# A change to a kernel

A Trainium2 kernel in raw Bass. Each change is traced through the code before it is run; then its result is given, and at the end why.

## The inputs

From the reference program:

~~~python
D_MODEL = 1024
BATCH = 1
SEQ = 256
DEPTH = 2
DEC_BATCH = 8
DEC_SEQ = 1
PAST_LEN = 2048
PAGE_SIZE = 128
N_HEADS = 8
HEAD_K = D_MODEL // N_HEADS
HEAD_V = D_MODEL // N_HEADS
CHUNK = 32
CONV_W = 3
D_FF = 7 * D_MODEL // 2
N_EXPERTS = 8
TOP_K = 2
N_EVEN = (DEPTH + 1) // 2
N_ODD = DEPTH // 2
EPS = 1e-6
kernel_name = "hgrn2_shortconv_moe_hybrid_step"
F32 = jnp.float32
_drawn_inputs = setup_inputs
def setup_inputs(seed: int = 0) -> dict:
    key = jax.random.key(seed)
    ks = jax.random.split(key, 20)
    n = lambda k, s, sc: jax.random.normal(k, s, F32) * sc
    D = D_MODEL
    return {
        "x_prompt": n(ks[0], (BATCH, SEQ, D), 1.0),
        "x_sample": n(ks[1], (DEC_BATCH, DEC_SEQ, D), 1.0),
        "state_hgrn": n(ks[2], (DEC_BATCH, N_EVEN, N_HEADS, HEAD_K, HEAD_V), 0.5),
        "state_conv": n(ks[3], (DEC_BATCH, N_ODD, CONV_W - 1, D), 1.0),
        "norm_mix": 1.0 + n(ks[4], (DEPTH, D), 0.02),
        "norm_ffn": 1.0 + n(ks[5], (DEPTH, D), 0.02),
        "norm_final": 1.0 + n(ks[6], (D,), 0.02),
        "hgrn_w_in": n(ks[7], (N_EVEN, D, 4 * D), D ** -0.5),
        "hgrn_lb": n(ks[8], (DEPTH + 1, D), 0.1),
        "hgrn_g_norm": 1.0 + n(ks[9], (N_EVEN, D), 0.02),
        "hgrn_w_out": n(ks[10], (N_EVEN, D, D), D ** -0.5),
        "conv_w_in": n(ks[11], (N_ODD, D, 3 * D), D ** -0.5),
        "conv_w": n(ks[12], (N_ODD, CONV_W, D), CONV_W ** -0.5),
        "conv_w_out": n(ks[13], (N_ODD, D, D), D ** -0.5),
        "ffn_w1": n(ks[14], (N_EVEN, D, D_FF), D ** -0.5),
        "ffn_w3": n(ks[15], (N_EVEN, D, D_FF), D ** -0.5),
        "ffn_w2": n(ks[16], (N_EVEN, D_FF, D), D_FF ** -0.5),
        "moe_router": n(ks[17], (N_ODD, D, N_EXPERTS), D ** -0.5),
        "moe_w1": n(ks[18], (N_ODD, N_EXPERTS, D, D_FF), D ** -0.5),
        "moe_w3": n(jax.random.fold_in(ks[19], 0), (N_ODD, N_EXPERTS, D, D_FF), D ** -0.5),
        "moe_w2": n(jax.random.fold_in(ks[19], 1), (N_ODD, N_EXPERTS, D_FF, D), D_FF ** -0.5),
    }
def setup_inputs(seed=0):
    import zlib
    import numpy as np
    out = dict(_drawn_inputs(seed))
    spreads = {}
    factors = {}
    for name, (base, spread) in spreads.items():
        noise = np.random.default_rng([zlib.crc32(name.encode()), seed]).standard_normal(out[name].shape)
        drawn = base * np.exp(spread * noise) if base else spread * noise
        out[name] = __import__('jax').numpy.asarray(drawn.astype(out[name].dtype))
    for name, factor in factors.items():
        out[name] = (out[name] * factor).astype(out[name].dtype)
    return out
~~~

## The kernel

This version passes the check below. Parts that the changes do not touch are left out, as marked.

~~~python
from contextlib import ExitStack
import concourse.bass as bass
from concourse import mybir
ALU = mybir.AluOpType
ACT = mybir.ActivationFunctionType
AX = mybir.AxisListType
F32 = mybir.dt.float32
F32R = mybir.dt.float32r
BF16 = mybir.dt.bfloat16
I32 = mybir.dt.int32
P = 128
EPS = 1e-6
# ... lines 13 to 17 left out
def build(nc, x_prompt, x_sample, state_hgrn, state_conv, norm_mix, norm_ffn, norm_final,
# ... lines 19 to 21 left out
    D = x_prompt.shape[2]
# ... lines 23 to 25 left out
    DT = D // P
# ... lines 27 to 33 left out
    FB = FF // FW
    E = moe_router.shape[2]
# ... lines 36 to 44 left out
    SLOTS = 3 * P
# ... lines 46 to 50 left out
    with ExitStack() as ctx:
# ... lines 52 to 76 left out
        before = keep("before", [P, P])
# ... lines 78 to 101 left out
        (xrows, vrows, brows), _ = region(
            R0, ("xrows", [P, TT, D], F32), ("vrows", [NV, P], F32), ("brows", [2 * B, D], F32))
# ... lines 104 to 128 left out
        (zeros,), o = region(R0 + 6 * size([P, 4, T], F32), ("zeros", [P, 2 * D], F32))
        assert o <= Z1
        UE = 2 + TP + 3 * B
        (zc, ue, yc, cg, cgr), o = region(
            R0, ("zc", [P, 2 * DT, T], F32), ("ue", [P, DT, UE], F32),
            ("yc", [P, DT, UE - 2], F32), ("cg", [P, DT, 2 + B], F32), ("cgr", [2 + B, D], F32))
        assert o <= N0
        conv_end = o
        (xr,), o = region(xh_at, ("xr", [P, TT, D], F32))
        assert o <= xh_at + 2 * size([P, DT, T], F32)
        (ybuf, gfin), o = region(xn_at, ("ybuf", [P, D], F32), ("gfin", [P, D], F32))
        assert o <= xh_at
        (xs, xgh, xgl, xg, hs, hx, hth, htl), o = region(
            R0, ("xs", [P, TT, D], F32), ("xgh", [P, DT, P], F32R), ("xgl", [P, DT, P], F32R),
            ("xg", [P, D], F32), ("hs", [P, FW], F32), ("hx", [P, FW], F32),
# ... lines 144 to 154 left out
        (gffn,), _ = region(W2_AT + 2 * size([P, PW], F32R), ("gffn", [P, D], F32))
        (back1, back2, yrows), _ = region(raw_at, ("back1", [P, TT, D], F32),
                                          ("back2", [P, TT, D], F32), ("yrows", [P, TT, D], F32))
        xg_rows = nc.dram_tensor("xg_rows", (E * SLOTS, D), F32).ap()
        y_rows = nc.dram_tensor("y_rows", (E * SLOTS, D), F32).ap()
        FILL = E * SLOTS // (FB - 1)
        assert FILL * (FB - 1) == E * SLOTS and FILL % (2 * P) == 0
# ... lines 162 to 167 left out
        def sem(name):
            if name not in sems:
                sems[name] = ctx.enter_context(nc.semaphore(name))
            return sems[name]
# ... lines 172 to 202 left out
        raw_loaded = [sem(f"raw_loaded{i}") for i in range(RAW)]
        hi_done, lo_done, used = sem("hi_done"), sem("lo_done"), sem("pieces_used")
        block = ctx.enter_context(nc.Block())
        def out_state(sp, h):
            sp.wait_ge(sem("state_new"), h + 1)
            sp.wait_ge(sem("state_read"), h + 1)
            sp.dma_start(hgrn_sample[:, 0, h].rearrange("b k v -> k b v"), st_of(h)
                         ).then_inc(sem(f"state_out{h % 4}"), 16)
        def jobs(eng, head, body):
            head(0, 0, 0)
            with eng.Fori(0, E - 1) as e:
                body(e, e, e * SLOTS, True)
            body(E - 1, E - 1, (E - 1) * SLOTS, False)
            more = eng.value_load(flag[0:1, NS:NS + 1], min_val=0, max_val=1)
            with eng.If(more > 0):
                count = eng.alloc_register("jobs_done")
                eng.reg_mov(count, E)
                with eng.Fori(1, 3) as c:
                    with eng.Fori(0, E) as e:
                        col = c * E + e
                        here = eng.value_load(flag[0:1, bass.ds(col, 1)], min_val=0, max_val=1)
                        with eng.If(here > 0):
                            k = eng.snap(count, min_val=E, max_val=3 * E)
                            head(k, e, e * SLOTS + c * P)
                            body(k, e, e * SLOTS + c * P, False)
                            eng.reg_add(count, count, 1)
                            eng.nop()
                        eng.end_ifs()
                        eng.nop()
            eng.end_ifs()
        @block.sync
        def _(sp):
            def chunk(n, src, slot=None):
                if slot is None:
                    slot = n % RAW
                if not isinstance(n, int) or n >= RAW:
                    sp.wait_ge(lo_done, n * 2 - (2 * RAW - 2))
                k, w = src.shape[1], src.shape[2]
                dst = raw[:, slot, :].rearrange("p (k w) -> p k w", k=k)
                sp.dma_start(dst, src).then_inc(raw_loaded[slot], 16)
            sp.dma_start(xrows[:, 0:BLK, :], x_prompt[0].rearrange("(b p) d -> p b d", p=P)
                         ).then_inc(sem("x_loaded"), 16)
            sp.dma_start(xrows[0:B, BLK, :], x_sample[:, 0, :]).then_inc(sem("x_loaded"), 16)
            for src, row in ((norm_mix, 0), (norm_ffn, 16), (norm_final, 32), (hgrn_lb, 40),
                             (hgrn_g_norm, 64), (conv_w[0], 72)):
                if len(src.shape) == 1:
                    v, n = src.rearrange("(a q) -> a q", q=P), 8
                else:
                    v, n = src.rearrange("r (a q) -> (r a) q", q=P), 8 * src.shape[0]
                sp.dma_start(vrows[row:row + n, :], v).then_inc(sem("small_loaded"), 16)
            sp.dma_start(brows[:, :], state_conv.rearrange("b o r d -> (b o r) d")
                         ).then_inc(sem("small_loaded"), 16)
            sp.dma_start(router[:, :, :], kp(moe_router[0])).then_inc(sem("small_loaded"), 16)
            for c in range(8):
                n = IN_ORDER[c]
                chunk(C_IN + c, kp(hgrn_w_in[0])[:, :, FW * n:FW * (n + 1)])
            for c in range(2):
                chunk(C_OUT + c, kp(hgrn_w_out[0])[:, :, FW * c:FW * (c + 1)])
            chunk(C_FFN, kp(ffn_w1[0])[:, :, 0:FW])
            def in_state(h):
                if h >= 4:
                    sp.wait_ge(sem(f"state_out{h % 4}"), 16)
                if h == 0:
                    sp.wait_ge(sem("q2_ready"), 2)
                if h == 2:
                    sp.wait_ge(sem("turned1"), 1)
                    sp.wait_ge(sem("padded"), 2)
                if h == 3:
                    sp.wait_ge(sem("o_mm"), 1)
                if h == 7:
                    sp.wait_ge(sem("d_mm"), 2 * BLK)
                sp.dma_start(st_of(h), state_hgrn[:, 0, h].rearrange("b k v -> k b v")
                             ).then_inc(sem(f"state_in{h % 4}"), 16)
            for h in range(4):
                in_state(h)
            out_state(sp, 0)
            for h in range(1, 4):
                out_state(sp, h)
                in_state(h + 3)
            in_state(7)
# ... lines 283 to 300 stand in the diff
                chunk(C_CIN + c, kp(conv_w_in[0])[:, :, FW * n:FW * (n + 1)])
            for c in range(2):
                chunk(C_COUT + c, kp(conv_w_out[0])[:, :, FW * c:FW * (c + 1)])
            def expert(w, e, k0, kn):
                tiles = w.shape[2] // P
                return w[0].rearrange("e (k p) n -> p (e k) n", p=P)[:, bass.ds(e * tiles + k0, kn), :]
            def rows_in(k, row):
                sp.wait_ge(sem("xg_turned"), k)
                sp.dma_start(xg[:, :], xg_rows[bass.ds(row, P), :]).then_inc(sem("xg_loaded"), 16)
            def head(k, e, row):
                n = k * JOB + C_MOE
                if not isinstance(k, int):
                    rows_in(k, row)
                chunk(n, expert(moe_w1, e, 0, DT)[:, :, 0:FW], 0)
                chunk(n + 1, expert(moe_w3, e, 0, DT)[:, :, 0:FW], 1)
            def body(k, e, row, ahead):
                n = k * JOB + C_MOE
                with sp.Fori(0, FB - 1) as i:
                    m = n + i * 3 + 2
                    cols = bass.ds(i * FW + FW, FW)
                    chunk(m, expert(moe_w1, e, 0, DT)[:, :, cols], 2)
                    chunk(m + 1, expert(moe_w3, e, 0, DT)[:, :, cols], 0)
                    chunk(m + 2, expert(moe_w2, e, i * 4, 4), 1)
                if ahead:
                    rows_in(k + 1, row + SLOTS)
                    chunk(n + (JOB - 1), expert(moe_w1, e + 1, 0, DT)[:, :, 0:FW], 2)
                    chunk(n + JOB, expert(moe_w3, e + 1, 0, DT)[:, :, 0:FW], 0)
                    chunk(n + (JOB + 1), expert(moe_w2, e, 4 * (FB - 1), 4), 1)
                else:
                    chunk(n + (JOB - 1), expert(moe_w2, e, 4 * (FB - 1), 4), 2)
                if not isinstance(k, int):
                    return
                sp.wait_ge(sem("flags"), 1)
            jobs(sp, head, body)
            for t in range(BLK):
                sp.wait_ge(sem(f"y_rows{t}"), 1)
                sp.dma_start(y_prompt[0, P * t:P * (t + 1), :], yrows[:, t, :]).then_inc(sem("stored"), 16)
            sp.wait_ge(sem(f"y_rows{BLK}"), 1)
            sp.dma_start(y_sample[:, 0, :], yrows[0:B, BLK, :]).then_inc(sem("stored"), 16)
            sp.wait_ge(sem("stored"), 16 * TT)
            for i in range(4):
                sp.wait_ge(sem(f"state_out{i}"), 32)
            sp.wait_ge(sem("prompt_state_out"), 32)
            sp.wait_ge(sem("conv_out"), 48)
        @block.gpsimd
        def _(pool):
            g = nc.gpsimd
            made = sem("pool_made")
            g.memset(ident[:, :], 0.0).then_inc(made, 1)
            g.memset(ones[:, :], 1.0).then_inc(made, 1)
            g.memset(causal[:, :], 1.0).then_inc(made, 1)
            g.memset(before[:, :], 1.0).then_inc(made, 1)
            g.memset(eps[:, :], EPS).then_inc(made, 1)
            g.iota(iota[:, :], [[1, P]], base=0, channel_multiplier=0,
                   allow_small_or_imprecise_dtypes=True).then_inc(made, 1)
            pool.wait_ge(made, 6)
            g.affine_select(out=ident[:, :], in_=ident[:, :], compare_op=ALU.not_equal, fill=1.0,
                            base=0, pattern=[[-1, P]], channel_multiplier=1).then_inc(made, 1)
            c3 = causal[:, :].rearrange("p (c t) -> p c t", t=CH)
            g.affine_select(out=causal[:, :], in_=causal[:, :], compare_op=ALU.is_ge, fill=0.0,
                            base=0, pattern=[[1, P]], channel_multiplier=-1).then_inc(made, 1)
            g.affine_select(out=before[:, :], in_=before[:, :], compare_op=ALU.is_gt, fill=0.0,
                            base=0, pattern=[[1, P]], channel_multiplier=-1).then_inc(made, 1)
            pool.wait_ge(made, 9)
            g.affine_select(out=c3, in_=c3, compare_op=ALU.is_ge, fill=0.0,
                            base=0, pattern=[[-CH, CPB], [0, CH]], channel_multiplier=1
                            ).then_inc(sem("consts"), 1)
            g.memset(pb[:, :, :], 0.0).then_inc(sem("pb_cleared"), 1)
            pool.wait_ge(sem("banded"), 1)
            pool.wait_ge(sem("kv_low"), 2)
            pool.wait_ge(sem("turned1"), 1)
            for u in range(2 * DT):
                h, j = u // 2, u % 2
                if u >= 2:
                    pool.wait_ge(sem("outer_mm"), u - 1)
                g.tensor_tensor(vbd[:, j, :, :],
                                vs[:, h, :].bitcast(F32).unsqueeze(1).to_broadcast([BR, 4, P]),
                                band[:, 4 * j:4 * j + 4].unsqueeze(2).to_broadcast([BR, 4, P]),
                                ALU.mult).then_inc(sem("vbd_ready"), 1)
# ... lines 380 to 385 stand in the diff
                pool.wait_ge(sem("xs_ready"), t + 1)
                for choice in range(2):
                    g.indirect_dma_start(
                        out=xg_rows[:, :],
                        out_offset=bass.IndirectOffsetOnAxis(ap=idx[0:rows[t], choice, t:t + 1], axis=0),
                        in_=xs[0:rows[t], t, :], in_offset=None).then_inc(sem("dispatched"), 16)
            pool.wait_ge(sem("dispatched"), 2 * TT * 16)
            g.dma_start(xg[:, :], xg_rows[0:P, :]).then_inc(sem("first_rows_loaded"), 16)
            pool.wait_ge(sem("all_stored"), 1)
            for t in range(TT):
                for choice, dst in ((0, back1), (1, back2)):
                    g.indirect_dma_start(
                        out=dst[0:rows[t], t, :], out_offset=None, in_=y_rows[:, :],
                        in_offset=bass.IndirectOffsetOnAxis(ap=idx[0:rows[t], choice, t:t + 1], axis=0)
                        ).then_inc(sem(f"returned{t}"), 16)
        @block.scalar
        def _(act):
            a = nc.scalar
            emitted = [0]
            def hi(p, slot, half, buf):
                n3 = (p // 2) // RAW + 1 if isinstance(p, int) else None
                if n3 is not None:
                    act.wait_ge(raw_loaded[slot], 16 * n3)
                    if p >= SPLIT:
                        act.wait_ge(used, p - SPLIT + 1)
                a.activation(whi[:, buf, :], raw[:, slot, PW * half:PW * (half + 1)],
                             ACT.Copy).then_inc(hi_done, 1)
            def split_to(p):
                while emitted[0] < p:
                    q = emitted[0]
                    hi(q, (q // 2) % RAW, q % 2, q % SPLIT)
                    emitted[0] += 1
            def step(p):
                split_to(p + 1 + AHEAD)
                act.wait_ge(used, p + 1)
            def squares(which, j):
                act.wait_ge(sem("x_ready_" + which), j + 1)
                a.activation(squares_of(which)[0][:, 4 * j:4 * j + 4, :], xT[:, 4 * j:4 * j + 4, :], ACT.Square
                             ).then_inc(sem("sq_" + which), 1)
            def high_half(which, j):
                act.wait_ge(sem("xn_" + which), 4 * j + 4)
                a.activation(xh[:, 4 * j:4 * j + 4, :], xn[:, 4 * j:4 * j + 4, :], ACT.Copy
                             ).then_inc(sem("xh_" + which), 1)
            def root(which):
                act.wait_ge(sem("ss_done_" + which), 1)
                a.activation(rs[:, :], ss_bank(which)[:, 0:T], ACT.Sqrt, bias=eps[:, :],
                             scale=1.0 / D).then_inc(sem("rs_" + which), 1)
            act.wait_ge(sem("x_turned"), 1)
            a.activation(xT[:, 0:4, :], quad("x0")[:, :, 0:T], ACT.Copy).then_inc(sem("x_ready_half"), 1)
            act.wait_ge(sem("x_ready_half"), 1)
            act.sem_inc(let_go("x0"), 2)
            act.wait_ge(sem("vec_turned"), 1)
            a.activation(vecs[:, :], quad("vec")[:, 0, 0:NV], ACT.Copy).then_inc(sem("vecs_copied"), 1)
            a.activation(bufT[:, :, :, :].rearrange("p d b r -> p (d b r)"),
                         quad("vec")[:, 1, 0:2 * B * DT], ACT.Copy).then_inc(sem("vecs_copied"), 1)
            act.wait_ge(sem("vecs_copied"), 2)
            act.sem_inc(let_go("vec"), 2)
            split_to(1)
            high_half("mix0", 0)
            high_half("mix0", 1)
            squares("mix0", 0)
            squares("mix0", 1)
            split_to(1 + AHEAD)
            root("mix0")
            act.wait_ge(sem("lb_shifted"), 1)
            a.activation(lbs[:, 0:3, :], lbs[:, 0:3, :], ACT.Exp).then_inc(sem("lb_exp"), 1)
            def values(g):
                act.wait_ge(sem(f"turned{g}"), 1)
                if g:
                    act.wait_ge(sem("o_mm"), g)
                a.activation(vtok[:, :, :, :].rearrange("p b h v -> p b (h v)"),
                             quad(f"t{g}")[:, 0:2, :], ACT.Copy).then_inc(sem("vtok_ready"), 1)
                act.wait_ge(sem("vtok_ready"), g + 1)
                act.sem_inc(let_go(f"t{g}"), 1)
            def heads_out(g):
                act.wait_ge(sem("o_mm"), g + 1)
                for b in range(BLK):
                    a.activation(oT[:, 4 * g:4 * g + 4, P * b:P * (b + 1)],
                                 quad(f"o{g}")[:, b, :].rearrange("p (h t) -> p h t", h=4), ACT.Copy
                                 ).then_inc(sem("o_copied"), 1)
# ... lines 466 to 579 left out
            act.dma_start(gffn[:, :], norm_ffn[1:2, :].to_broadcast([P, D])).then_inc(sem("gffn_loaded"), 16)
# ... lines 581 to 631 left out
            a.activation(tk[:, 10, :], tk[:, 9, :], ACT.Sqrt, bias=eps[:, :], scale=1.0 / D
# ... lines 633 to 640 left out
            act.dma_start(gfin[:, :], norm_final[None, :].to_broadcast([P, D])).then_inc(sem("gfin_loaded"), 16)
# ... lines 642 to 658 left out
            def body(k, e, row, ahead):
# ... lines 660 to 694 left out
                act.dma_start(y_rows[bass.ds(row, P), :], ybuf[:, :]).then_inc(sem("y_stored"), 16)
# ... lines 696 to 699 left out
            for t in range(TT):
# ... lines 701 to 705 left out
                a.activation(tk[0:r, 12, t:t + 1], tk[0:r, 12, t:t + 1], ACT.Sqrt, bias=eps[0:r, :],
                             scale=1.0 / D).then_inc(sem("rt_final"), 1)
        @block.vector
        def _(dve):
# ... lines 710 to 749 left out
            rstd4 = rstd[:, :].unsqueeze(1).to_broadcast([P, 4, T])
# ... lines 751 to 809 left out
            def keys_queries(j):
# ... lines 811 to 815 left out
                then(v.tensor_tensor(
                    chunks(half(zf, j), 1, NC), chunks(half(zq, j), 1, NC),
                    half(plast, j)[:, :, 0:NC - 1].unsqueeze(3).to_broadcast([P, 4, NC - 1, CH]),
                    ALU.mult))
                dve.sem_inc(sem("q2_ready"), 1)
            def keys_scores(g):
# ... lines 822 to 829 left out
                then(v.tensor_tensor(
                    amask[:, :, :, :].rearrange("p b h t -> p (b h) t"),
                    quad(f"a{g}")[:, 0:2, :].rearrange("p b (h t) -> p (b h) t", h=4),
                    causal[:, :].unsqueeze(1).to_broadcast([P, BLK * 4, P]), ALU.mult))
# ... lines 834 to 896 left out
            then(v.tensor_tensor(router[:, :, :], router[:, :, :],
                                 vecs[:, VN["ffn1"]:VN["ffn1"] + DT].unsqueeze(2).to_broadcast([P, DT, E]),
# ... lines 899 to 943 left out
            for t_, src in ((kpad, kk), (vpad, z[:, 2 * DT:3 * DT, :])):
                v.tensor_copy(t_[:, :, :].rearrange("p h (i c) -> p h i c", c=32)[:, :, :, 0:B],
                              src[:, :, TP:T].unsqueeze(2).to_broadcast([P, DT, 3, B])
                              ).then_inc(sem("padded"), 1)
            keys_scores(1)
            for n, (t_, r0, bank) in enumerate(((ks, 64, 0), (vs, 32, 2))):
# ... lines 950 to 977 left out
                step(p + 1)
                then(v.tensor_tensor(xT[:, 4 * c:4 * c + 4, :], xT[:, 4 * c:4 * c + 4, :],
                                     quad(name)[:, :, 0:T], ALU.add))
                dve.sem_inc(let_go(name), 2)
            for c in range(2):
                add_quad(f"out{c}", c, 2 * (C_OUT + c))
                half_ready("ffn0", c)
                if c == 0:
                    step(2 * C_OUT + 2)
                low_half("ffn0", c)
                add_squares("ffn0", c)
            root_inverse("ffn0")
            P0 = 2 * C_FFN
            split_to(P0 + 4)
            def lo_rel(base, reg):
                n = base // 2
                dve.wait_ge(hi_done, reg * 6 + (base + 1))
                lo_ins(n % RAW, base % 2, whi[:, base % SPLIT, :], wlo[:, base % SPLIT, :])
            def ffn_scale(b, last):
                dve.wait_ge(used, last)
                if not isinstance(b, int) or b >= 1:
                    dve.wait_ge(sem("fx_ready"), b)
                v.tensor_tensor(fs[:, :, :], QA[:, :, 0:T], rstd4, ALU.mult
                                ).then_inc(sem("h1_scaled"), 1)
            def ffn_mul(b, last):
                dve.wait_ge(used, last)
                if not isinstance(b, int) or b >= 1:
                    dve.wait_ge(sem("fl_ready"), b)
                v.tensor_tensor(fx[:, :, :], QB[:, :, 0:T], rstd4, ALU.mult
                                ).then_inc(sem("h3_scaled"), 1)
                dve.wait_ge(sem("fs_ready"), b + 1)
                dve.wait_ge(sem("h3_scaled"), b + 1)
                v.tensor_tensor(fx[:, :, :], fx[:, :, :], fs[:, :, :], ALU.mult
                                ).then_inc(sem("fx_ready"), 1)
            def ffn_low(b, fh=fh, fl=fl):
                dve.wait_ge(sem("fh_ready"), b + 1)
                v.tensor_tensor(fl[:, :, :], fx[:, :, :], fh[:, :, :].bitcast(F32), ALU.subtract
                                ).then_inc(sem("fl_ready"), 1)
            def ffn_add(b, j, last):
                if j == 0:
                    dve.wait_ge(sem("w2_half"), b + 1)
                else:
                    dve.wait_ge(used, last)
                v.tensor_tensor(xT[:, 4 * j:4 * j + 4, :], xT[:, 4 * j:4 * j + 4, :],
                                (QA, QB)[j][:, :, 0:T], ALU.add).then_inc(sem("x_added"), 1)
            dve.sem_inc(sem("x_added"), 2)
            ffn_scale(0, P0 + 2)
            dve.wait_ge(sem("h1_scaled"), 1)
            dve.sem_inc(let_go("up0"), 2)
            split_to(P0 + 6)
            ffn_mul(0, P0 + 4)
            dve.sem_inc(let_go("up1"), 2)
            ffn_low(0)
            b0 = P0 + 4
            def ffn_block(i, last):
                lo_rel(b0 + 2, i)
                lo_rel(b0 + 3, i)
                ffn_scale(i + 1, i * 6 + (b0 + 2))
                lo_rel(b0 + 4, i)
                lo_rel(b0 + 5, i)
                ffn_mul(i + 1, i * 6 + (b0 + 4))
                if last:
                    ffn_low(i + 1, fh_last, fl_last)
                lo_rel(b0 + 6, i)
                ffn_add(i, 0, None)
                lo_rel(b0 + 7, i)
                ffn_add(i, 1, i * 6 + (b0 + 6))
                if not last:
                    ffn_low(i + 1)
            with dve.Fori(0, FB - 2) as i:
                ffn_block(i, False)
            ffn_block(FB - 2, True)
            emitted[0] = P0 + 4 + 6 * (FB - 1) + 2
            for j in range(2):
                ffn_add(FB - 1, j, P0 + 4 + 6 * (FB - 1) + 2)
                dve.wait_ge(sem("x_added"), 2 * FB + 1 + j)
                half_ready("mix1", j)
                low_half("mix1", j)
                add_squares("mix1", j)
                split_to(2 * C_CIN + 1 + j)
# ... lines 1058 to 1068 stand in the diff
                step(p + 1)
                kind, j = c // 2, c % 2
                ds = slice(4 * j, 4 * j + 4)
                name = f"cin{c}"
                if kind == 0:
                    then(v.tensor_tensor(zcc[:, ds, :], quad(name)[:, :, 0:T], rstd4, ALU.mult))
                    dve.sem_inc(let_go(name), 2)
                    then(v.tensor_tensor(zcc[:, ds, :], zcc[:, ds, :], rstd4, ALU.mult))
                elif kind == 1:
                    dve.wait_ge(sem("ue_ready"), 2)
                    v.tensor_tensor(ue[:, ds, 2:S0], zcc[:, ds, 0:TP], quad(name)[:, :, 0:TP],
                                    ALU.mult).then_inc(sem("ue_ready"), 1)
                    v.tensor_tensor(ues[:, ds, :, 2], zcc[:, ds, TP:T], quad(name)[:, :, TP:T],
                                    ALU.mult).then_inc(sem("ue_ready"), 1)
                    dve.wait_ge(sem("ue_ready"), 2 * j + 4)
                    dve.sem_inc(let_go(name), 2)
                    for d in range(4 * j, 4 * j + 4):
                        v.tensor_scalar(yc[:, d, :], ue[:, d, 0:n], vec("cw0", d), None, ALU.mult
                                        ).then_inc(sem("yc0"), 1)
                    for tap in (1, 2):
                        for d in range(4 * j, 4 * j + 4):
                            dve.wait_ge(sem(f"yc{tap - 1}"), d + 1)
                            v.scalar_tensor_tensor(out=yc[:, d, :], in0=ue[:, d, tap:tap + n],
                                                   scalar=vec(f"cw{tap}", d), in1=yc[:, d, :],
                                                   op0=ALU.mult, op1=ALU.add
                                                   ).then_inc(sem(f"yc{tap}"), 1)
                    dve.wait_ge(sem("yc2"), 4 * j + 4)
                    v.tensor_tensor(zb[:, ds, 0:TP], yc[:, ds, 0:TP], rstd4[:, :, 0:TP], ALU.mult
                                    ).then_inc(sem("ycr"), 1)
                    v.tensor_tensor(zb[:, ds, TP:T], yc[:, ds, S0:UE - 2:3], rstd4[:, :, TP:T],
                                    ALU.mult).then_inc(sem("ycr"), 1)
                    if j == 1:
                        v.tensor_copy(cg[:, :, 0:2], ue[:, :, TP:S0]).then_inc(sem("cg_ready"), 1)
                        v.tensor_copy(cg[:, :, 2:2 + B], ues[:, :, :, 2]).then_inc(sem("cg_ready"), 1)
                else:
                    dve.wait_ge(sem("ycr"), 2 * j + 2)
                    v.tensor_tensor(xn[:, ds, :], zb[:, ds, :], quad(name)[:, :, 0:T], ALU.mult
                                    ).then_inc(sem("by"), 2)
                    dve.wait_ge(sem("by"), 2 * j + 2)
                    dve.sem_inc(let_go(name), 2)
                    if j == 0:
                        step(p + 2)
                    low_half("cout", j)
            for c in range(2):
                if c == 0:
                    step(2 * C_COUT)
                    step(2 * C_COUT + 1)
                else:
                    split_to(2 * C_MOE)
                    dve.wait_ge(used, 2 * C_COUT + 4)
                then(v.tensor_tensor(xT[:, 4 * c:4 * c + 4, :], xT[:, 4 * c:4 * c + 4, :],
                                     quad(f"cout{c}")[:, :, 0:T], ALU.add))
                dve.sem_inc(let_go(f"cout{c}"), 2)
                dve.sem_inc(sem("x_ready_ffn1"), 1)
                if c == 0:
                    dve.wait_ge(hi_done, 2 * C_MOE + 1)
                    lo_ins(0, 0, *bufs(0))
                    dve.wait_ge(sem("conv_out"), 48)
                    dve.wait_ge(sem("prompt_state_out"), 32)
                    v.memset(tk[:, 9:11, :], 0.5).then_inc(sem("rt_cleared"), 1)
                    then(v.memset(lg[:, :, :], 0.0))
                    then(v.tensor_scalar(iote[:, :], iota[:, 0:E], -1.0, float(E), ALU.mult, ALU.add))
                    then(v.tensor_scalar(base[:, :], iota[:, 0:E], float(SLOTS), None, ALU.mult))
                    then(v.tensor_copy(before_bf[:, :], before[:, :]))
                    then(v.tensor_copy(ones_bf[:, :], ones[:, :]))
            dve.wait_ge(sem("lg_mm"), 1)
            then(v.tensor_copy(lg[:, 0:BLK, :], quad("route")[:, 0, 0:BLK * E].rearrange(
                "p (t e) -> p t e", e=E)))
            then(v.tensor_copy(lg[0:B, BLK, :], quad("route")[0:B, 0, BLK * E:TT * E]))
            def bc(t):
                return t.unsqueeze(2).to_broadcast([P, TT, E])
            iob = iote[:, :].unsqueeze(1).to_broadcast([P, TT, E])
            for n, oh in ((0, oh1), (1, oh2)):
                then(v.tensor_reduce(tk[:, n, :], lg[:, :, :], AX.X, ALU.max))
                then(v.tensor_tensor(wt[:, :, :], lg[:, :, :], bc(tk[:, n, :]), ALU.is_equal))
                then(v.tensor_tensor(wt[:, :, :], wt[:, :, :], iob, ALU.mult))
                then(v.tensor_reduce(tk[:, 2, :], wt[:, :, :], AX.X, ALU.max))
                then(v.tensor_tensor(oh[:, :, :], wt[:, :, :], bc(tk[:, 2, :]), ALU.is_equal))
                if n == 0:
                    then(v.scalar_tensor_tensor(out=lg[:, :, :], in0=oh[:, :, :], scalar=-3e38,
# ... lines 1149 to 1166 left out
            then(v.tensor_tensor(sel[:, :, :], rk, base[:, :].unsqueeze(1).to_broadcast([P, TT, E]),
# ... lines 1168 to 1267 left out
            for t in range(TT):
# ... lines 1269 to 1271 left out
                v.scalar_tensor_tensor(out=yrows[0:r, t, :], in0=back1[0:r, t, :],
                                       scalar=tk[0:r, 13, t:t + 1], in1=gfin[0:r, :],
                                       op0=ALU.mult, op1=ALU.mult).then_inc(sem(f"y_rows{t}"), 1)
        @block.tensor
        def _(pe):
# ... lines 1277 to 1454 left out
            def down(base, b, reg, fh=fh, fl=fl):
                pe.wait_ge(lo_done, base + 2 if reg is None else reg * 6 + (base + 2))
                pe.wait_ge(sem("fl_ready"), b + 1)
                for j in range(2):
                    for d in range(4):
                        for k in range(4):
                            c = (k % 2) * D + (4 * j + d) * P
# ... lines 1462 to 1571 left out
            def body(k, e, row, ahead):
# ... lines 1573 to 1578 left out
                def down_m(nth, q, reg, begin, last):
                    pe.wait_ge(sem("htl_ready"), nth + 1)
                    for half in range(2):
                        piece(k, q + half, reg)
                        high, low = bufs(q + half)
                        for c in range(2):
                            f = 2 * half + c
                            for j in range(2):
                                w = slice(D * c + 512 * j, D * c + 512 * (j + 1))
# ... lines 1588 to 1631 left out
def kernel(**inputs):
# ... lines 1633 to 1642 left out
    for i, shape in enumerate(_OUTS):
# ... lines 1644 to 1647 left out
~~~

## The check

Each version is built for the chip and then run in the instruction-level simulator with its race detector on. The run must end, and the outputs must be finite and agree with the reference within bounds. A version can fail by a data race, a semaphore race, a deadlock, NaN or inf, wrong values, a read of memory that it has not written, or a refusal by the build. The simulator fills memory that was never written with NaN and refuses most reads of bytes that still belong to an earlier tile. The race detector takes semaphore waits and drains, with what follows from them, as order. Queue order serves between TensorE's matmuls and transposes, except in the row-tile case below; on another engine it does not order a compute instruction's write after an earlier compute instruction's read, whatever the distance. It also counts as data races, when nothing orders them, two engines on one PSUM bank and 32-partition quadrant, reads included; two matmuls from different row tiles of one tiling mode into one bank and quadrant; and two Pool instructions in which different Q7 cores both read or both write the same 16 partitions, the cores being counted from each operand's start partition. A wait on an engine's compute instruction covers its earlier compute instructions. Most reads of SBUF or PSUM bytes last written under another tensor's name are refused, padding included.

## Change 1, to the kernel above

~~~diff
--- before.py
+++ after.py
@@ -283,18 +283,11 @@
             for h in range(4, DT):
                 out_state(sp, h)
             chunk(C_FFN + 1, kp(ffn_w3[0])[:, :, 0:FW])
-            def zero_rows(dst, i):
-                sp.dma_start(dst[bass.ds(i * FILL, FILL), :].rearrange("(p r s) n -> p r (s n)", p=P, s=2),
-                             zeros[:, :].unsqueeze(1).to_broadcast([P, FILL // P // 2, 2 * D])
-                             ).then_inc(sem("zero_filled"), 16)
-            sp.wait_ge(sem("zeros_made"), 1)
             with sp.Fori(0, FB - 1) as i:
                 n = i * 3 + (C_FFN + 2)
                 chunk(n, kp(ffn_w1[0])[:, :, bass.ds(i * FW + FW, FW)], (C_FFN + 2) % RAW)
-                zero_rows(xg_rows, i)
                 chunk(n + 1, kp(ffn_w3[0])[:, :, bass.ds(i * FW + FW, FW)], (C_FFN + 3) % RAW)
                 chunk(n + 2, kp(ffn_w2[0])[:, bass.ds(i * 4, 4), :], (C_FFN + 4) % RAW)
-                zero_rows(y_rows, i)
             chunk(C_FFN + 3 * FB - 1, kp(ffn_w2[0])[:, 4 * (FB - 1):4 * FB, :])
             for c in range(6):
                 n = CIN_ORDER[c]
@@ -380,6 +373,13 @@
             pool.wait_ge(sem("xh_out"), 2)
             pool.wait_ge(sem("xl_out"), 2)
             g.memset(zeros[:, :], 0.0).then_inc(sem("zeros_made"), 1)
+            pool.wait_ge(sem("zeros_made"), 1)
+            for i in range(FB - 1):
+                for n, dst in enumerate((xg_rows, y_rows)):
+                    g.dma_start(dst[FILL * i:FILL * (i + 1), :].rearrange("(p r s) n -> p r (s n)", p=P, s=2),
+                                zeros[:, :].unsqueeze(1).to_broadcast([P, FILL // P // 2, 2 * D])
+                                ).then_inc(sem("zero_filled"), 16)
+                    pool.wait_ge(sem("zero_filled"), 16 * (2 * i + n + 1))
             pool.wait_ge(sem("zero_filled"), 32 * (FB - 1))
             pool.wait_ge(sem("idx_ready"), 1)
             for t in range(TT):
@@ -1058,11 +1058,11 @@
             root_inverse("mix1")
             S0 = 2 + TP
             ues = ue[:, :, S0:UE].rearrange("p d (b r) -> p d b r", r=3)
+            dve.wait_ge(sem("zero_filled"), 32 * (FB - 1))
             v.memset(ue[:, :, 0:2], 0.0).then_inc(sem("ue_ready"), 1)
             v.tensor_copy(ues[:, :, :, 0:2], bufT[:, :, :, :]).then_inc(sem("ue_ready"), 1)
             zb, zcc = zc[:, 0:DT, :], zc[:, DT:2 * DT, :]
             n = UE - 2
-            dve.wait_ge(sem("zero_filled"), 32 * (FB - 1))
             for c in range(6):
                 p = 2 * (C_CIN + c)
                 step(p)
~~~

### Trace

1. Hunks in order.
   - SP: removes `zero_rows`, `sp.wait_ge(sem("zeros_made"), 1)` and twelve fills of `xg_rows`/`y_rows` from the `Fori(0, FB - 1)` loop. The `chunk` calls stay.
   - Pool: after the memset of `zeros`, adds a wait on `zeros_made` and twelve DMAs on the Pool queue, each adding 16 to `zero_filled` and each followed by a wait.
   - DVE: moves the wait for `zero_filled` at 32 * (FB - 1) above the first two writes of `ue`.

2. Numbers. D = 1024, FF = 3584, and FW is 512 by the passing assert on FILL, so FB = 7 and FB - 1 = 6. E * SLOTS = 8 * 384 = 3072, so FILL = 512 and 512 % 256 = 0. T = 256 + 8 = 264, DT = 8, UE = 2 + 256 + 24 = 282.

3. Do the new access patterns match? For i = 0 the destination is rows 0:512, split as p = 128, r = 2, s = 2, giving [128, 2, 2048]. The source is `zeros` [128, 2048] broadcast to [128, 512 // 128 // 2 = 2, 2048]. For i = 3 the rows are 1536:2048. For i = 5 they are 2560:3072, the end of both tensors. Shapes agree and every row is named once. The source repeats, which a DMA source may do. Both sides are F32, so there is no cast, and a plain HBM store may be issued from GpSimd. Each DMA has 128 × 2 runs of 8 KiB, and only one is in flight, so ring pressure is small. The patterns are legal and cover what the removed ones covered.

4. Semaphore values. i = 0, n = 0: increment to 16, wait 16. i = 0, n = 1: 32, wait 32. i = 3, n = 0: 112, wait 16 * 7 = 112. i = 5, n = 1: 192, wait 16 * 12 = 192. The next line, `pool.wait_ge(sem("zero_filled"), 32 * (FB - 1))`, also asks 192. Could one wait be met by different increments? The Trainium skill's DMA page warns that two DMAs in flight on one semaphore can fill each other's count. Here the second is not issued before the first has all 16, so each value has one meaning. The DVE wait asks for the final total.

5. Does the first fill read `zeros` before it is made? `g.memset(zeros...)` increments `zeros_made`, and `pool.wait_ge(sem("zeros_made"), 1)` stands before the first DMA. SP's wait on that semaphore is gone, and with it every SP access to `zeros`.

6. What else did the removed SP wait order? It put SP's later DMAs after Pool's `xh_out`, `xl_out` and `vbd` work. SP's later SBUF writes are `chunk` into `raw`, guarded by `lo_done`, and `xg` in `rows_in`, guarded by `xg_turned`. The printed raw destinations do not depend on `zeros_made`, and slots had been reused through `lo_done` since the input projections. SP's later `xg_rows` read follows `xg_turned`, whose first value needs `xg` loaded by Pool after `dispatched`, after 192. The lines that raise `xg_turned` are left out, but they are untouched.

7. What else did the removed fills order? They shared SP's queue with the weight chunks, and a wait on a later chunk's `raw_loaded` covered them. Now only `zero_filled` covers them, so every writer of the bytes of `zeros` must be looked at.

8. Layout relative to R0. One [P, 4, T] F32 is 4 * 264 * 4 = 4224 bytes, so `zeros` is 25344 to 33536. `zc` is 16 * 264 * 4 = 16896, ending at 16896. `ue` is 8 * 282 * 4 = 9024, ending at 25920. `yc` is 8 * 280 * 4 = 8960, ending at 34880. So the tail of `ue` and most of `yc` lie on `zeros`.

9. Which early writes touch it? `ue[:, 7, 0:2]` starts at 16896 + 7 * 1128 = 24792, below `zeros`. `ues[:, 7, :, 0:2]` begins at 24792 + 258 * 4 = 25824, inside `zeros`. That `tensor_copy` stood above the wait in the old order, covered by chunk loads behind the last fill. With fills on Pool that cover is lost, but the moved `dve.wait_ge(sem("zero_filled"), 32 * (FB - 1))` now precedes both `ue` writes. `zc`, `yc`, `cg` writes come later still on DVE.

10. Does FFN work lie on `zeros`? `fs`, `fx`, `fh`, `fl` and the `_last` pair have left-out addresses. In the old order the last `y_rows` fill was issued after the w2 chunk of i = 5, while `ffn_mul(6)` and the `fh_last` and `fl_last` writes need only that trip's w1 and w3 pieces. An overlap would thus have raced before the change too. They are therefore clear of `zeros`.

11. Does the `mix1` norm touch `zeros`? `squares("mix1", j)` on ACT runs before DVE's moved wait and formerly stood behind chunk C_FFN + 20, issued after the last fill. The address of `squares_of` is left out. The conv tensors end at 34880 + 320 + 4096 = 39296 and are asserted `<= N0`, which puts N0 beyond the end of `zeros` at 33536; nothing printed places the squares below N0. `high_half` and `low_half` write near `xh_at`, below `R0`, where this region starts. No fault is shown here, but the closure is incomplete.

12. Later users: `xs` (to 12288), `xg` (20480 to 24576), `hs` (24576 to 26624) and those after it share R0. `hs` overlaps `zeros`, but expert work follows DVE's conv path, which is behind 192.

13. DRAM. Dispatch scatters into `xg_rows` follow Pool's own wait at 192. ACT's `y_rows` stores need expert results, which need `xg` loaded after that same wait. Both zero fills are complete before either.

14. Can it hang? The fills wait only on `zeros_made` and themselves, and Pool's earlier waits (`xh_out`, `xl_out` at 2) are unchanged. DVE's moved wait sits where `mix1` is done; Pool needs nothing from DVE between the memset and 192, since `idx_ready` is waited on after the fills. No cycle arises. DVE holding the shared port can only delay descriptors.

15. Weighing: shapes, counts and DRAM order hold. The riskiest new ordering is `v.tensor_copy(ues[:, :, :, 0:2], ...)` against the Pool-queue reads of `zeros`, closed by the moved wait at 192. The unseen squares address is what remains. The forecast is a pass.

Verdict before the run: it passes the check (chance of passing: 87 in 100).

### Result

The version passed the check. It also gave the right result on a Trainium2 chip.

## Why change 1 passed

A near version failed with a data race:

~~~text
RaceCondition: Single-core race (core 0)
WRITE(ue_102) without proper synchronization with prior op READ(zeros_100) that updates zero_filled to 192, but this WRITE only waited on zero_filled >= 0. The prior op is SDMA packets on SWDGE queue 0 (qPoolDynamic) engines 0,1,2,3,4,5,6,7,8,9,10,11,12,13,14,15 (#11 on engine 0).
Prior Instruction I-695 :  PL DMACopy wait:S[zero_filled]>=176 out=[dt.float32@y_rows_set+2621440:[[2048, 256], [1, 1], [1, 2048]]] in=[dt.float32@zeros_100_set:[[2048, 128], [0, 2], [1, 2048]]] queue=qPoolDynamic mode=Copy oob_is_err=True cce_op=AluOpType.bypass single_packet=False ant_dge_precooked=False  update:S[zero_filled]+=16
[cut]
~~~

From that version to this one:

~~~diff
--- before.py
+++ after.py
@@ -1059,9 +1059,9 @@
             S0 = 2 + TP
             ues = ue[:, :, S0:UE].rearrange("p d (b r) -> p d b r", r=3)
+            dve.wait_ge(sem("zero_filled"), 32 * (FB - 1))
             v.memset(ue[:, :, 0:2], 0.0).then_inc(sem("ue_ready"), 1)
             v.tensor_copy(ues[:, :, :, 0:2], bufT[:, :, :, :]).then_inc(sem("ue_ready"), 1)
             zb, zcc = zc[:, 0:DT, :], zc[:, DT:2 * DT, :]
             n = UE - 2
-            dve.wait_ge(sem("zero_filled"), 32 * (FB - 1))
             for c in range(6):
                 p = 2 * (C_CIN + c)
~~~

The easy break is `v.tensor_copy(ues[:, :, :, 0:2], bufT[:, :, :, :])`. By the `region` calls, `zeros` starts 25344 bytes past R0 and ends at 33536. `ue` covers 16896 to 25920, and `ues` for d = 7 begins at 25824, inside `zeros`. The memset of `ue[:, 7, 0:2]` begins at 24792, below `zeros`, so the racing write is likely the `tensor_copy`; the message names only `ue_102`.

The last fill, I-695, waits for 176 and raises `zero_filled` to 192 when it has read `zeros`. In the near version both `ue` writes stood above `dve.wait_ge(sem("zero_filled"), 32 * (FB - 1))`, hence "only waited on zero_filled >= 0". Moving that line above them orders them after 192.

In the kernel before the change the wait was equally late, but the fills sat on SP's queue ahead of later weight chunks. The `raw_loaded` waits on those chunks likely covered them. On Pool's queue nothing else does. The deciding rule, from the message and the Trainium skill's DMA page, is that the full completion count, not part of it, orders other work after a DMA. The near version's damage on a chip is not run.

The trace in hindsight. The forecast was right. Step 9 decided it: it placed the `ues` write at 25824 inside `zeros`, named the lost cover and closed it with the moved wait; the near version's message confirms the pair. Step 2 says "FW is 512 by the passing assert". The value is right but the ground is false: FW = 896 gives FB = 4 and FILL = 1024, which passes too. The eight `hgrn_w_in` chunks covering 4 * D = 4096 columns give 512, and the count of 192 in the message agrees. Step 10 says that `ffn_mul(6)` needs only that trip's w1 and w3 pieces, but `ffn_block` runs `lo_rel(b0 + 4, i)` and `lo_rel(b0 + 5, i)`, the w2 pieces, before it; that w2 chunk is still issued ahead of the last `y_rows` fill, so the slip does not by itself cover the fill. Steps 6, 10 and 11 rest partly on left-out lines (`xg_turned`, the FFN buffers and ACT's order around them, the address of `squares_of`). The pass reports no race there in the simulator. The other counts, among them 16 * 12 = 192 and the end of `hs` at 26624, recount correctly.

To carry over. When DMAs that read a buffer move to another engine's queue, list every later writer of those bytes under any name, and check that each is still ordered after the DMAs, as by a wait for their full count, since cover from later DMAs on the old queue is gone.
